# A change to a kernel

A Trainium2 kernel in raw Bass. Each change is traced through the code before it is run; then its result is given, and at the end why.

## The inputs

From the reference program:

~~~python
D_MODEL = 1024
BATCH = 1
SEQ = 256
DEPTH = 2
CHUNK = 64
Q_BLOCK = 128
HEAD_DIM = 64
N_GROUP_HEADS = 4
N_GROUPS = 4
D_MIX = N_GROUPS * N_GROUP_HEADS * HEAD_DIM
EPS = 1e-6
A_HEADS = N_GROUP_HEADS
A_Q_LORA = 192
A_KV_LORA = 128
A_NOPE = 64
A_ROPE = 32
A_V = HEAD_DIM
ROPE_BASE = 10000.0
B_HEADS = N_GROUP_HEADS
B_HALF = HEAD_DIM // 2
B_V = HEAD_DIM
C_HEADS = N_GROUP_HEADS
C_PREV_CHUNKS = 8
C_REL_CLIP = 128
D_HEADS = N_GROUP_HEADS
D_KV_HEADS = 2
D_WINDOW = 128
D_PREV_CHUNKS = D_WINDOW // CHUNK - 1
T5_BUCKETS = 32
T5_MAX_DIST = 128
T5_HEADS = B_HEADS + D_HEADS
PEER_HEADS = 8
PEER_N_KEYS = 128
PEER_EXPERTS = PEER_N_KEYS * PEER_N_KEYS
PEER_D_KEY = 256
PEER_TOPK = 16
PEER_BLOCK = 128
A_COLS = A_Q_LORA + A_KV_LORA + A_ROPE
B_COLS = 3 * B_HEADS * HEAD_DIM
C_COLS = 3 * C_HEADS * HEAD_DIM
D_COLS = D_HEADS * HEAD_DIM + 2 * D_KV_HEADS * HEAD_DIM
P_IN = A_COLS + B_COLS + C_COLS + D_COLS
kernel_name = "hybrid_parallel_heads_peer_encoder"
def setup_inputs(seed: int = 0) -> dict:
    key = jax.random.key(seed)
    ks = jax.random.split(key, 24)
    def nrm(k, shape, scale):
        return jax.random.normal(k, shape, F32) * scale
    def gain(k, shape):
        return 1.0 + 0.02 * jax.random.normal(k, shape, F32)
    return {
        "x": nrm(ks[0], (BATCH, SEQ, D_MODEL), 1.0),
        "norm_mix": gain(ks[1], (DEPTH, D_MODEL)),
        "w_in": nrm(ks[2], (DEPTH, D_MODEL, P_IN), D_MODEL ** -0.5),
        "mla_q_norm": gain(ks[3], (DEPTH, A_Q_LORA)),
        "mla_kv_norm": gain(ks[4], (DEPTH, A_KV_LORA)),
        "w_uq": nrm(ks[5], (DEPTH, A_Q_LORA, A_HEADS * (A_NOPE + A_ROPE)), A_Q_LORA ** -0.5),
        "w_ukv": nrm(ks[6], (DEPTH, A_KV_LORA, A_HEADS * (A_NOPE + A_V)), A_KV_LORA ** -0.5),
        "qkn_a": gain(ks[7], (DEPTH, 2, A_NOPE + A_ROPE)),
        "qkn_b": gain(ks[8], (DEPTH, 2, B_HALF)),
        "diff_lambda": nrm(ks[9], (DEPTH, 4, B_HALF), 0.1),
        "qkn_c": gain(ks[10], (DEPTH, 2, HEAD_DIM)),
        "relpos_c": nrm(ks[11], (DEPTH, C_HEADS, 2 * C_REL_CLIP + 1), 0.1),
        "qkn_d": gain(ks[12], (DEPTH, 2, HEAD_DIM)),
        "sinks_d": nrm(ks[13], (DEPTH, D_HEADS), 0.5),
        "t5_bias": nrm(ks[14], (T5_BUCKETS, T5_HEADS), 0.1),
        "norm_out": gain(ks[15], (DEPTH, D_MIX)),
        "w_out": nrm(ks[16], (DEPTH, D_MIX, D_MODEL), D_MIX ** -0.5),
        "norm_ffn": gain(ks[17], (DEPTH, D_MODEL)),
        "peer_wq": nrm(ks[18], (DEPTH, D_MODEL, PEER_HEADS * PEER_D_KEY), D_MODEL ** -0.5),
        "peer_keys": nrm(ks[19], (DEPTH, PEER_HEADS, 2, PEER_N_KEYS, PEER_D_KEY // 2), (PEER_D_KEY // 2) ** -0.5),
        "peer_u": nrm(ks[20], (DEPTH, PEER_EXPERTS, D_MODEL), D_MODEL ** -0.5),
        "peer_v": nrm(ks[21], (DEPTH, PEER_EXPERTS, D_MODEL), PEER_HEADS ** -0.5),
    }
def setup_inputs(seed=0):
    import zlib
    import numpy as np
    out = dict(_drawn_inputs(seed))
    spreads = {}
    factors = {'mla_q_norm': 3.414, 'qkn_b': 2.897, 'qkn_d': 3.008, 'sinks_d': 64.0}
    for name, (base, spread) in spreads.items():
        noise = np.random.default_rng([zlib.crc32(name.encode()), seed]).standard_normal(out[name].shape)
        drawn = base * np.exp(spread * noise) if base else spread * noise
        out[name] = __import__('jax').numpy.asarray(drawn.astype(out[name].dtype))
    for name, factor in factors.items():
        out[name] = (out[name] * factor).astype(out[name].dtype)
    return out
~~~

## The kernel

This version passes the check below. Parts that the changes do not touch are left out, as marked.

~~~python
from contextlib import ExitStack
import math
import numpy as np
import concourse.bass as bass
from concourse import mybir
F32 = mybir.dt.float32
F32R = mybir.dt.float32r
U32 = mybir.dt.uint32
F16 = mybir.dt.float16
ALU = mybir.AluOpType
ACT = mybir.ActivationFunctionType
X = mybir.AxisListType.X
P = 128
D = 1024
SEQ = 256
NT = SEQ // P
KD = D // P
# ... lines 18 to 21 left out
HD = 64
Q_LORA, KV_LORA, NOPE, ROPE = 192, 128, 64, 32
AQK = NOPE + ROPE
A0, B0, C0, D0, P_IN = 0, 352, 1120, 1888, 2400
KR0 = Q_LORA + KV_LORA
CHUNKS = [(A0, 352, Q_LORA + KV_LORA), (B0, 512, 512), (C0, 512, 512), (D0, 512, 384), (B0 + 512, 256, 0), (C0 + 512, 256, 0)]
NWC = len(CHUNKS)
STATS = [[(0, 1, Q_LORA), (Q_LORA, 1, KV_LORA)], [(0, 16, 32)], [(0, 8, 64)], [(0, 6, 64)]]
NSTAT = 32
PH, NK, TOPK, DK = 8, 128, 16, 128
NSEG = PH * 2
OCT = 8
NO = NK // OCT
NS = 96
DT = SEQ - NS
# ... lines 37 to 47 left out
SPARE_FREE = (4, 4, 8, 8, 8, 8, 8, 16, 16, 16, 16, 16)
USES = NO - QA + 3
FREE_ROWS, LAST_ROW_AT = 12, 118
UBANKS = (1, 3, 4, 5)
YBANKS = (0, 2, 1, 3)
# ... lines 53 to 59 stand in the diff
KORDER = (0, 2, 1, 3, 4, 6, 5, 7)
HK = KD // 2 * P
NSMALL = 24 + 9 + 2 * AQK + P + 4 + 2
NBIAS = 13
def t5_bucket(rel):
# ... lines 65 to 75 left out
    half = ROPE // 2
# ... lines 77 to 133 left out
def over(ap, axis, n):
    a = ap.unsqueeze(axis)
    shape = list(a.shape)
    shape[axis] = n
    return a.broadcast_to(shape)
def build(nc, t, out):
    ctx = ExitStack()
    with ctx:
        ctx.enter_context(nc.allow_non_contiguous_dma(reason="gains laid one to a partition"))
        def sb(name, shape, dt=F32):
            return ctx.enter_context(nc.sbuf_tensor(name, shape, dt))
        def sem(name):
            return ctx.enter_context(nc.semaphore(name))
        x = sb("x", [P, NT, D])
        nat = sb("nat", [P, 4, D])
        with ExitStack() as early:
            fhl, wh, wl = (early.enter_context(nc.sbuf_tensor(name, shape, F32R)) for name, shape in (
                ("fhl", [P, 2, KD, SEQ]), ("wh", [P, 2, KD * P]), ("wl", [P, 2, KD * P])))
        fh, fl = fhl[:, 0, :, :], fhl[:, 1, :, :]
# ... lines 153 to 155 left out
        ident, iota = sb("ident", [P, P]), sb("iota", [P, P])
# ... lines 157 to 159 left out
        root, root2, magic = sb("root", [P, NT, NSTAT]), sb("root2", [P, NT, NSTAT]), sb("magic", [P, NT, NSTAT], U32)
        mhalf = magic[:, :, :].bitcast(F32)
        small = sb("small", [P, NSMALL])
        gain = small[:, 0:24].rearrange("p (u k) -> p u k", u=3)
# ... lines 164 to 173 left out
        ss, ms, rs = sb("ss", [P, NT, NSTAT]), sb("ms", [P, NT, NSTAT]), sb("rs", [P, NT, NSTAT])
        negmax, rsum = sb("negmax", [P, 4, 4]), sb("rsum", [P, 4, 4])
        sinke, rinv = sb("sinke", [P, 4, 4]), sb("rinv", [P, 4, 4])
        rsq = sb("rsq", [P, NT, NSEG])
# ... lines 178 to 184 left out
        ps = ctx.enter_context(nc.psum_tensor("ps", [P, 8, 512], F32))
        def part(col, n):
            return grid[:, col:col + n]
        junk = part(2048, 2048).rearrange("p (t d) -> p t d", t=NT)
        oall = part(2048, 2048).rearrange("p (t h d) -> p t h d", t=NT, h=HEADS)
        win = [part(4096 + KD * sum(w for _, w, _ in CHUNKS[:c]), KD * n).rearrange("p (k n) -> p k n", k=KD)
               for c, (_, n, _) in enumerate(CHUNKS)]
        wout = part(15104, KD * D).rearrange("p (k n) -> p k n", k=KD)
        qt = part(6144, 20 * SEQ).rearrange("p (u t) -> p u t", u=20)
        kt = part(11264, 9 * SEQ).rearrange("p (u t) -> p u t", u=9)
        qka = part(4096, NT * 8 * AQK).rearrange("p (t h d) -> p t h d", t=NT, h=8)
        va = part(5632, NT * 256).rearrange("p (t n) -> p t n", t=NT)
# ... lines 197 to 203 stand in the diff
        scores = part(0, 3 * 512).rearrange("p (b n) -> p b n", b=3)
        pt = [part(1536, 512), part(32192, 512)]
        wq = [part(c, KD * 512).rearrange("p (k n) -> p k n", k=KD) for c in (6144, 10240, 23296, 15104)]
        qst = part(4096, 2 * SEQ).rearrange("p (b t) -> p b t", b=2)
        qsst = part(4608, 2 * SEQ).rearrange("p (b t) -> p b t", b=2)
        sraw = part(27392, 2 * NSEG * NK).rearrange("p (t s k) -> p t s k", t=NT, s=NSEG)
        grid8 = part(0, NK * DT).rearrange("p (q s t) -> p q s t", s=OCT, t=DT)
        gridt = part(0, NK * DT).rearrange("p (j g b k) -> p g b j k", j=NK, b=4, k=GT)
        late = part(NA * DT, NB * DT).rearrange("p (a n) -> p a n", n=OCT * DT)
# ... lines 213 to 221 left out
        keyt = ab[:, :].rearrange("p (s k) -> p s k", s=NSEG)
# ... lines 223 to 230 left out
        xf = part(NK * DT, KD * DT).rearrange("p (k t) -> p k t", k=KD)
# ... lines 232 to 253 left out
        def square_x(tt, half):
            c = slice(half * 512, half * 512 + 512)
            return nc.scalar.activation(junk[:, tt, c], x[:, tt, c], ACT.Square, accum_out=sx[:, half, tt:tt + 1])
        names = {}
        def S(name):
            if name not in names:
                names[name] = sem(name)
            return names[name]
        ld_bias, ld_up, ld_wout, rms_ready = (S(n) for n in ("ld_bias", "ld_up", "ld_wout", "rms_ready"))
        ld_wq = [S(f"ld_wq{c}") for c in range(4)]
        nat_in = [S(f"nat_in{s}") for s in range(OCT)]
# ... lines 265 to 294 stand in the diff
                (NB // OCT, "ones_ready"),
                (3, "picked"),
                (12, "h_ready"),
                (15, "sc_done sc_read negmax_ready probs_ready pt_done pt_ready pv_done o_ready"),
                (16, "ld_bias ld_wout ld_wq0 ld_wq1 ld_wq2 ld_wq3 qp_done qst_ready ks_done sraw_ready wq_high "
                 "wq_rest gain_in"),
                (24, "fh_ready fl_ready"),
# ... lines 302 to 340 left out
            def step(self, ins):
                ins.then_inc(self.s, 1)
                self.n = self.n + 1
                self.eng.wait_ge(self.s, self.n)
# ... lines 345 to 358 left out
        pieces = [(win[c][:, k, :], CHUNKS[c][1]) for c in range(NWC) for k in KORDER]
# ... lines 360 to 362 left out
        TBANK = (0, 2, 1, 3)
        def of_input(n):
            k = KORDER[n]
            return k, ps[:, TBANK[k // 2], k % 2 * SEQ:k % 2 * SEQ + SEQ]
# ... lines 367 to 382 left out
        with nc.Block() as block:
            @block.sync
            def _(sp):
                for l in range(DEPTH):
# ... lines 387 to 438 left out
                    for b in range(NA):
# ... lines 440 to 442 left out
                        elif 4 <= b < 4 + NE:
                            sp.wait_ge(qp_done, past[qp_done] + SPARE_FREE[b - 4])
# ... lines 445 to 452 left out
                    def fetch_oct_v(q):
                        for s in range(OCT):
                            sp.wait_ge(y_done, past[y_done] + q * OCT + (s + 1 - OCT))
                            fetch_v(q, s)
                    if l == DEPTH - 1:
                        loop(sp, 1, NO, fetch_oct_v)
                        for half in range(2):
                            c = slice(half * 512, half * 512 + 512)
                            for tt in range(NT):
                                sp.wait_ge(x_ready, past[x_ready] + (2 * NT + half * NT + tt + 1))
# ... lines 463 to 466 left out
                    else:
                        load_small(l + 1)
                        parts_left = [w for w in WIN_PARTS if w[0] < CHUNKS_IN_V]
                        for q in range(1, NO):
                            for s in range(OCT):
                                sp.wait_ge(y_done, past[y_done] + q * OCT + (s + 1 - OCT))
# ... lines 473 to 479 left out
                        sp.wait_ge(y_done, past[y_done] + NK)
# ... lines 481 to 483 left out
            def _(pool):
                for l in range(DEPTH):
                    past = earlier(l)
                    if l:
                        pool.wait_ge(y_done, past[y_done])
                    for n, (src, w) in enumerate(pieces):
                        if n == NPI + 4:
                            pool.wait_ge(rs0_ready, past[rs0_ready] + 1)
                            for hs in (slice(0, 8), slice(8, HEADS)):
# ... lines 493 to 499 stand in the diff
                        pool.wait_ge(wq_high, past[wq_high] + s + 1)
                        nc.gpsimd.tensor_tensor(wl[:, s % 2, :].rearrange("p (k c) -> p k c", k=KD), wq_seg(s),
                                                wh[:, s % 2, :].bitcast(F32).rearrange("p (k c) -> p k c", k=KD),
                                                ALU.subtract).then_inc(wq_rest, 1)
                    pool.wait_ge(prepped, past[prepped] + 1)
                    nc.gpsimd.dma_start(gain_row, t["ffn_rows"][l]).then_inc(gain_in, 16)
                    def gather(m):
                        if m >= OCT:
                            pool.wait_ge(gath_used, past[gath_used] + m - OCT + 1)
                        if m > NR + FREE_ROWS:
                            pool.wait_ge(y_done, past[y_done] + (m - NR - FREE_ROWS) * LAST_ROW_AT // (NR - 1 - FREE_ROWS))
                        nc.gpsimd.indirect_dma_start(gath[m % OCT], None, u_rows if m < NR else v_rows, bass.IndirectOffsetOnAxis(
                            ap=lists[:, 3, NH + m % NR:NH + m % NR + 1].bitcast(U32), axis=0)).then_inc(gath_in[m % OCT], 16)
                    pool.wait_ge(picked, past[picked] + 2)
                    for m in range(2 * NR):
                        if m == NH:
                            pool.wait_ge(picked, past[picked] + 3)
                        gather(m)
                        if m == NR:
                            nc.gpsimd.memset(yt[:, :, own], 0.0).then_inc(yt_cleared, 1)
            @block.tensor
            def _(pe):
                for l in range(DEPTH):
# ... lines 523 to 525 left out
                    def mm(dst, a, b, first, last):
                        return nc.tensor.matmul(dst, a, b, start=first, stop=last)
                    if l == 0:
                        pe.wait_ge(s_ident, 16)
                    def turn_input(tt, k, src, done, last=NT - 1):
                        c = k % 2 * SEQ + tt * P
                        ins = tr(ps[:, TBANK[k // 2], c:c + P], src)
                        if tt == last and k % 2:
                            ins.then_inc(done, 1)
                    for half in range(2):
                        for tt in range(NT):
                            if l == 0:
                                pe.wait_ge(s_x[half][tt], 16)
                            elif tt == 0:
                                pe.wait_ge(x_ready, past[x_ready] + (half * NT - NT))
                            for k in range(half * 4, half * 4 + 4):
                                turn_input(tt, k, x[:, tt, k * P:k * P + P], xt_done)
                    def keep_busy(bank, n, col=0):
                        for _ in range(n):
                            tr(ps[:, bank, col:col + P], ident[:, :])
                    def piece(n, banks, k, c0=0, fresh=0):
                        w = pieces[n][1]
                        if fresh:
                            pe.wait_ge(fh_ready, past[fh_ready] + fresh)
                        pe.wait_ge(w_high, past[w_high] + n + 1)
                        for i, (a_, w_) in enumerate(((fh, wh4), (fh, wl4), (fl, wh4))):
                            if i == 1:
                                pe.wait_ge(w_rest, past[w_rest] + n + 1)
                            if i == 2 and fresh:
                                pe.wait_ge(fl_ready, past[fl_ready] + fresh)
                            for tt in range(NT):
                                tk = slice(tt * P, (tt + 1) * P)
                                ins = mm(ps[:, banks[tt], c0:c0 + w], a_[:, k, tk], w_[:, n % 4, 0:w], k == 0 and i == 0, k == KORDER[-1] and i == 2)
                        ins.then_inc(w_used, 1)
# ... lines 560 to 572 left out
                    def up_project():
                        pe.wait_ge(cqt_ready, past[cqt_ready] + 1)
                        pe.wait_ge(ld_up, past[ld_up] + 32)
                        for tt in range(NT):
                            tk = slice(tt * P, (tt + 1) * P)
# ... lines 578 to 634 left out
                    def turn(g):
                        kind, tt, ms_ = groups[g]
                        pe.wait_ge(probs_ready, past[probs_ready] + g + 1)
                        if g == 1:
                            pe.wait_ge(h_ready, past[h_ready] + NWC * NT)
# ... lines 640 to 666 left out
                            mix(i - 3)
                    keep_busy(4, WARM_HEADS)
                    for half in range(2):
                        for tt, scaled in ((1, heads_ready), (0, heads0_ready)):
                            pe.wait_ge(scaled, past[scaled] + half + 1)
# ... lines 672 to 689 stand in the diff
                        for tt in range(NT):
                            tk = slice(tt * P, (tt + 1) * P)
                            mm(ps[:, 6 + s % 2, tk], qst[:, s % 2, tk], keyt[:, s, :], True, True)
# ... lines 693 to 725 stand in the diff
                        if b >= 4:
                            pe.wait_ge(act_stored, past[act_stored] + b - 3)
                        for k in range(KD):
                            ins = mm(ps[:, UBANKS[b % 4], 0:DT], slot[:, k * P:(k + 1) * P], xf[:, k, :], k == 0, k == KD - 1)
                        ins.then_inc(prod_done, 1)
                    def product(q, s):
                        pe.wait_ge(nat_in[s], past[nat_in[s]] + q * 16 + 16 * (4 - QA))
                        pe.wait_ge(act_stored, past[act_stored] + q * OCT + (s - 3))
                        for k in range(KD):
                            ins = mm(ps[:, UBANKS[s % 4], 0:DT], slots[s][:, k * P:(k + 1) * P], xf[:, k, :], k == 0, k == KD - 1)
                        ins.then_inc(prod_done, 1)
                    def turn_lists():
# ... lines 738 to 742 left out
                        ins.then_inc(lists_t, 1)
# ... lines 744 to 763 left out
                    def block_v(q, s):
                        pe.wait_ge(nat_in[s], past[nat_in[s]] + q * 16 + 16 * (USES + 1))
                        first, last = isinstance(q, int) and q + s == 0, isinstance(q, int) and q * OCT + s == NK - 1
                        for k in range(KD):
                            ins = mm(block_y(k), slots[s][:, k * P:(k + 1) * P], at(grid8, q, s), first and k % 2 == 0, last and k % 2 == 1)
                            if last and k % 2 and k < KD - 1:
                                ins.then_inc(y_chunk, 1)
                        ins.then_inc(y_done, 1)
# ... lines 772 to 782 left out
                    pe.wait_ge(yt_cleared, past[yt_cleared] + 1)
                    for k in range(KD):
                        if k % 2 == 0:
                            turned_by = (yt_act, yt_dve)[k // 2 % 2]
                            pe.wait_ge(turned_by, past[turned_by] + k // 4 + 1)
                        for tt in range(NT):
                            ins = tr(ps[:, 4 + k // 4 * 2 + tt, k % 4 * P:k % 4 * P + P], yt[:, k, tt * P:tt * P + P])
                        if k % 4 == 3:
                            ins.then_inc(y_turned, 1)
            @block.scalar
            def _(act):
# ... lines 794 to 801 stand in the diff
                                elif l == 0:
                                    act.wait_ge(s_x[half][tt], 16)
                                else:
                                    act.wait_ge(x_ready, past[x_ready])
                                square_x(tt, half).then_inc(xsq_done, 1)
                    def evict(n):
                        c, tt = n // NT, n % NT
                        a, w, nw = CHUNKS[c]
                        src = ps[:, in_bank(c, tt), in_col(c):in_col(c) + w]
                        act.wait_ge(w_used, past[w_used] + (c + 1) * KD)
                        act.wait_ge(rms_ready, past[rms_ready] + 1)
                        if nw:
                            if n >= 2:
                                act.wait_ge(sq_used, past[sq_used] + n - 1)
                            A(hsq[:, n % 2, 0:nw], src[:, 0:nw], ACT.Square, scale=rsx[:, tt, :]).then_inc(hsq_ready, 1)
                        A(h[:, tt, a:a + w], src, ACT.Copy, scale=rsx[:, tt, :]).then_inc(h_ready, 1)
# ... lines 818 to 821 left out
                    def evict_units(g, part_=None):
# ... lines 823 to 827 left out
                        else:
                            dst = qt[0:AQK, 16 + 2 * (g - 6):18 + 2 * (g - 6), :] if g < 8 else kt[0:AQK, 5 + 2 * (g - 8):7 + 2 * (g - 8), :]
# ... lines 830 to 832 left out
                    def turn_y(chunks):
                        for j in (0, 2):
                            act.wait_ge(y_chunk, chunks + j + 1)
                            A(yt[:, 2 * j:2 * j + 2, NS:], y_pair(j), ACT.Copy).then_inc(yt_act, 1)
                    def high_input(u, lo=0, hi=KD):
                        act.wait_ge(pre_small[l], 16)
                        done, before = ((xt_done, 0), (ht_done, 0), (xt_done, 4))[u]
                        for n in range(lo, hi):
                            k, src = of_input(n)
                            act.wait_ge(done, past[done] + before + k // 2 + 1)
                            if n >= 2:
                                act.wait_ge(fl_ready, past[fl_ready] + KD * u + n - 1)
                            A(fh[:, k, :], src, ACT.Copy, scale=gain[:, u, k:k + 1]).then_inc(fh_ready, 1)
                    def high_pieces(a, b):
                        for n in range(a, b):
# ... lines 848 to 853 left out
                            if n >= 4:
                                act.wait_ge(w_used, past[w_used] + n - 3)
                            src, w = pieces[n]
                            A(wh4[:, n % 4, 0:w], src, ACT.Copy).then_inc(w_high, 1)
# ... lines 858 to 893 left out
                    act.wait_ge(gqm_ready, past[gqm_ready] + 1)
# ... lines 895 to 919 left out
                    def turned(g):
# ... lines 921 to 923 left out
                        A(pt[g % 2], ps[:, 3 + g % 3, :], ACT.Copy).then_inc(pt_ready, 1)
                    def root_of(src, dst, n):
                        act.wait_ge(mean_ready, past[mean_ready] + n)
                        A(dst, src, ACT.Sqrt).then_inc(root_ready, 1)
                    def square_heads(tt, need):
                        act.wait_ge(o_ready, past[o_ready] + need)
                        A(osq[:, tt, :, :].rearrange("p h d -> p (h d)"), oall[:, tt, :, :].rearrange("p h d -> p (h d)"), ACT.Square).then_inc(osq_ready, 1)
# ... lines 931 to 943 left out
                    A(osq_bcd, oall[:, 1, 4:HEADS, :], ACT.Square).then_inc(osq_ready, 1)
                    A(lamt[:, 7:8], ones[:, :], ACT.Sqrt)
                    act.wait_ge(o_ready, past[o_ready] + NG)
                    A(osq[:, 1, 0:4, :], oall[:, 1, 0:4, :], ACT.Square).then_inc(osq_ready, 1)
                    root_of(ms[:, :, 0:HEADS], root[:, :, 0:HEADS], 1)
                    high_input(1)
                    high_pieces(NPI + 4, len(pieces))
                    def high_q(s):
# ... lines 952 to 966 stand in the diff
                    for s in range(NSEG):
                        act.wait_ge(qp_done, past[qp_done] + s + 1)
                        if s >= 2:
# ... lines 970 to 975 stand in the diff
                            raw_scores(s - 1)
                    raw_scores(NSEG - 1)
                    def gelu(q, s):
                        act.wait_ge(prod_done, past[prod_done] + q * OCT + (s + 1))
                        A(at(grid8, q, s), ps[:, UBANKS[s % 4], 0:DT], ACT.Gelu_apprx_tanh).then_inc(act_stored, 1)
                    def late_gelu(q, s):
# ... lines 982 to 984 left out
                        A(gelus[:, s % 4, :], ps[:, UBANKS[s % 4], 0:DT], ACT.Gelu_apprx_tanh).then_inc(act_stored, 1)
# ... lines 986 to 1007 left out
                    A(best[:, :, :], best[:, :, :], ACT.Exp).then_inc(wexp_ready, 1)
                    A(lamt[:, 6:7], ones[:, :], ACT.Gelu_apprx_tanh)
                    for s in range(OCT):
                        gelu(QA - 2, s)
                        if s >= 4:
                            A(late[:, s - 4, :], over(ones[:, 0], 1, OCT * DT), ACT.Copy).then_inc(ones_ready, 1)
                    for s in range(OCT):
                        gelu(QA - 1, s)
                        if s < 6:
                            A(late[:, 4 + s, :], over(ones[:, 0], 1, OCT * DT), ACT.Copy).then_inc(ones_ready, 1)
                        if s == 3:
                            act.wait_ge(lists_t, past[lists_t] + 1)
# ... lines 1020 to 1022 left out
                            A(wkt[:, :], ps[:, 7, 0:SEQ], ACT.Copy).then_inc(listt_ready, 1)
                            act.wait_ge(listt_ready, past[listt_ready] + 1)
# ... lines 1025 to 1029 left out
                    act.wait_ge(gath_used, past[gath_used] + NR)
                    A(acts[:, :], dots[:, :], ACT.Gelu_apprx_tanh).then_inc(acts_ready, 1)
# ... lines 1032 to 1034 left out
            def _(dve):
                ch = Chain(dve, dve_chain)
                for l in range(DEPTH):
# ... lines 1038 to 1056 left out
                    def mean_by_root(c, scale, n):
                        m, mh, r, y, y2 = ms[c], mhalf[c], rs[c], root[c], root2[c]
                        v.tensor_scalar(m, ss[c], scale, EPS, ALU.mult, ALU.add).then_inc(mean_ready, 1)
                        dve.wait_ge(mean_ready, past[mean_ready] + n)
                        ch.did(v.tensor_scalar(mh, m, -0.5, None, ALU.mult))
                        dve.wait_ge(root_ready, past[root_ready] + n)
# ... lines 1063 to 1066 left out
                    def mean_ps(w, scales):
                        m, y, u = (a[:, :, 0:w] for a in stat)
                        mh, t_ = ms[:, :, 0:w], root2[:, :, 0:w]
                        for c, (a, b, scale) in enumerate(scales):
                            ins = v.tensor_scalar(m[:, :, a:b], m[:, :, a:b], scale, EPS, ALU.mult, ALU.add)
                        ch.step(ins)
                        ch.step(v.tensor_scalar(u.bitcast(U32), m.bitcast(U32), 1, None, ALU.logical_shift_right))
                        v.tensor_scalar(mh, m, -0.5, None, ALU.mult)
                        ch.step(v.tensor_scalar(y.bitcast(U32), u.bitcast(U32), -1.0, float(0x5f3759df), ALU.mult, ALU.add))
                        for i in range(3):
                            ch.step(v.tensor_tensor(t_, mh, y, ALU.mult))
# ... lines 1078 to 1088 stand in the diff
                                                   op0=ALU.mult, op1=ALU.subtract).then_inc(fl_ready, 1)
                    def mean_x():
                        dve.wait_ge(xsq_done, past[xsq_done] + 2 * 2 * NT)
                        ch.step(v.tensor_tensor(ss[:, :, 0], sx[:, 0, :], sx[:, 1, :], ALU.add))
                        mean_by_root((slice(None), slice(0, NT), slice(0, 1)), 1.0 / D, 2)
                    dve.wait_ge(pre_small[l], 16)
                    rest_input(0)
                    dve.wait_ge(fl_ready, past[fl_ready] + KD)
                    dve.wait_ge(xsq_done, past[xsq_done] + 2 * NT)
                    ch.step(v.tensor_tensor(stat[0][:, :, 0], sx[:, 0, :], sx[:, 1, :], ALU.add))
                    v.tensor_copy(rsx[:, :, :], mean_ps(1, [(0, 1, 1.0 / D)])).then_inc(rms_ready, 1)
# ... lines 1100 to 1103 left out
                    ins.then_inc(gqm_ready, 1)
                    l2 = lam4[:, :, :].rearrange("p (a b) d -> p a b d", b=2)
                    ch.step(v.tensor_tensor(l2[:, :, 0, :], l2[:, :, 0, :], l2[:, :, 1, :], ALU.mult))
                    v.tensor_reduce(lamt[:, 0:2], l2[:, :, 0, :], X, ALU.add).then_inc(lam_ready, 1)
                    def square_sums(c):
                        groups_ = STATS[c]
                        if c:
                            dve.wait_ge(rs_used, past[rs_used] + c)
                        else:
                            dve.wait_ge(rms_ready, past[rms_ready] + 1)
                        for tt in range(NT):
                            n = c * NT + tt
                            dve.wait_ge(hsq_ready, past[hsq_ready] + n + 1)
# ... lines 1117 to 1120 left out
                            ins.then_inc(sq_used, 1)
                    def norm_chunk(c):
# ... lines 1123 to 1125 left out
                        dve.wait_ge(sq_used, past[sq_used] + c * NT + NT)
# ... lines 1127 to 1130 left out
                        dve.wait_ge(h_ready, past[h_ready] + c * NT + NT)
# ... lines 1132 to 1143 left out
                        ins.then_inc(hn_ready, 1)
                        dve.wait_ge(hn_ready, past[hn_ready] + c + 1)
                        dve.sem_inc(rs_used, 1)
# ... lines 1147 to 1193 left out
                    def biased(g):
# ... lines 1195 to 1200 left out
                        src = ps[:, b, 0:m * n]
                        dst = scores[:, b, 0:m * n]
# ... lines 1203 to 1222 left out
                    def mixed(g):
# ... lines 1224 to 1229 left out
                        src = ps[:, 6 + g % 2, 0:m * HD]
# ... lines 1231 to 1238 left out
                        else:
                            h0 = HROW[kind] + ms_[0][3]
                            v.tensor_tensor(oall[:, tt, h0:h0 + m, :], src.rearrange("p (h d) -> p h d", d=HD),
                                            over(rinv[:, b, 0:m], 2, HD), ALU.mult).then_inc(o_ready, 1)
# ... lines 1243 to 1256 left out
                    mean_by_root((slice(None), slice(0, NT), slice(0, HEADS)), 1.0 / HD, 1)
                    ch.step(v.tensor_scalar(rs[:, :, 4:8], rs[:, :, 4:8], lam_init[:, 1:2], None, ALU.mult))
                    dve.sem_inc(rs0_ready, 1)
                    for hs in (slice(0, 8), slice(8, HEADS)):
                        v.tensor_tensor(oall[:, 1, hs, :], oall[:, 1, hs, :], over(rs[:, 1, hs], 2, HD), ALU.mult).then_inc(heads_ready, 1)
                    rest_input(1)
# ... lines 1263 to 1280 stand in the diff
                                for tt in range(NT)]
                        ch.before()
                        if 0 in parts:
                            for raw, m, xi, tmp in both:
                                ch.did(v.max(m[:, 0:8], raw))
# ... lines 1286 to 1299 left out
                    r_ss, r_ms, r_y, r_y2, r_u = (w[:, :, 0:NSEG] for w in (ss, ms, root, root2, magic))
# ... lines 1301 to 1311 left out
                    def scaled_values():
                        ch.did(v.tensor_copy(itf, iti.bitcast(U32)))
                        v.tensor_tensor(vt, vt, over(rsq[:, :, :].rearrange("p t s -> p (t s)"), 2, TOPK), ALU.mult).then_inc(prepped, 1)
# ... lines 1315 to 1337 left out
                    def decode(g, i):
# ... lines 1339 to 1353 left out
                        if i == 5:
                            ch.did(v.tensor_tensor(same_b.rearrange("p c k m -> p (c k) m"), over(rest_s, 2, TOPK), over(iota_s, 1, 64), ALU.is_equal))
                        if i == 6:
                            ch.did(v.tensor_tensor(same_key, same_b, over(key_s[:, 4 * g:4 * g + 4, :], 2, TOPK), ALU.mult))
                        if i == 7:
                            ch.did(v.tensor_reduce(j_, same_key.rearrange("p c k m -> p (c k) m"), X, ALU.add))
# ... lines 1360 to 1366 stand in the diff
                            root_round(r_y)
# ... lines 1368 to 1373 stand in the diff
                            ch.before()
                            scaled_values()
                        if n == 7:
                            for a in range(4):
                                ch.did(sums(a, TOPK // (a + 1)))
                        if n == 8:
                            for w, src in ((rank_s, rank[:, 0:TOPK - 1]), (width_s, rank[:, TOPK - 1:]), (iota_s, iota[:, 0:TOPK])):
                                ch.did(v.tensor_copy(w, src))
# ... lines 1382 to 1389 left out
                        if n == 30:
                            ch.before()
                            ch.step(v.tensor_copy(esum[:, :], best[:, :, 0]))
                            v.tensor_tensor(best[:, :, :], best[:, :, :], over(esum[:, :], 2, TOPK), ALU.subtract).then_inc(best_shift, 1)
                        if 31 <= n < 63:
                            decode((n - 31) // 8, (n - 31) % 8)
                        if n == 63:
                            dve.wait_ge(wexp_ready, past[wexp_ready] + 1)
# ... lines 1398 to 1400 left out
                            v.tensor_tensor(best[:, :, :], best[:, :, :], over(esum[:, :], 2, TOPK), ALU.mult).then_inc(lists_ready, 1)
# ... lines 1402 to 1407 left out
                        if n == 66:
                            ins.then_inc(picked, 1)
                        if n == 64:
# ... lines 1411 to 1413 left out
                            ins.then_inc(picked, 1)
                        if n == 65:
                            dve.wait_ge(gain_in, past[gain_in] + 16)
                            v.scalar_tensor_tensor(out=xs[own, :], in0=x[own, 0, :], scalar=rs[own, 0, 0:1], in1=gain_row,
                                                   op0=ALU.mult, op1=ALU.mult).then_inc(picked, 1)
# ... lines 1419 to 1423 left out
                    def helped(j):
                        if j:
                            dve.wait_ge(gath_used, past[gath_used] + j * NH)
# ... lines 1427 to 1535 left out
~~~

## The check

Each version is built for the chip and then run in the instruction-level simulator with its race detector on. The run must end, and the outputs must be finite and agree with the reference within bounds. A version can fail by a data race, a semaphore race, a deadlock, NaN or inf, wrong values, a read of memory that it has not written, or a refusal by the build. The simulator fills memory that was never written with NaN and refuses most reads of bytes that still belong to an earlier tile.

## Change 1, to the kernel above

~~~diff
--- before.py
+++ after.py
@@ -53,7 +53,7 @@
 PAIRS = [(a, b) for a in range(TOPK) for b in range(TOPK) if (a + 1) * (b + 1) <= TOPK]
 FIRST = [sum(TOPK // (c + 1) for c in range(a)) for a in range(TOPK)]
 NC = len(PAIRS)
-WARM_HEADS, WARM_X, WARM_MIX = 28, 28, 5
+WARM_HEADS, WARM_MIX = 28, 5
 CHUNKS_IN_V = 1
 WIN_PARTS = [(c, k, sum(n for _, n, _ in CHUNKS[:c]) * KD + (k + 1) * CHUNKS[c][1]) for c in range(NWC) for k in range(KD)]
 NCOMB = NT * PH
@@ -197,7 +197,7 @@
         probs = part(13568, 3 * 512).rearrange("p (b n) -> p b n", b=3)
         osq = part(4096, 2048).rearrange("p (t h d) -> p t h d", t=NT, h=HEADS)
         h = part(23296, NT * P_IN).rearrange("p (t n) -> p t n", t=NT)
-        xn2 = part(4096, NT * D).rearrange("p (t n) -> p t n", t=NT)
+        all_ones, diag, rs_row = part(0, P), part(P, DT), part(512, DT)
         bias = part(28096, 13 * SEQ).rearrange("p (b k) -> p b k", b=13)
         qsq = part(2048, NT * 8 * AQK).rearrange("p (t h d) -> p t h d", t=NT, h=8)
         dqn = part(3584, NT * 256).rearrange("p (t g v d) -> p t g v d", t=NT, g=2, v=2)
@@ -265,30 +265,30 @@
         spare_in = [S(f"spare_in{e}") for e in range(NE)]
         gath_in = [S(f"gath_in{b}") for b in range(OCT)]
         dve_chain = S("dve_chain")
-        (xsq_done, xn_ready, xt_done, w_high, w_rest, w_used, h_ready, hsq_ready, sq_used, gqm_ready, hn_ready, rs_used, kr_ready,
+        (xsq_done, xt_done, w_high, w_rest, w_used, h_ready, hsq_ready, sq_used, gqm_ready, hn_ready, rs_used, kr_ready,
          cqt_done, cqt_ready, up_done, up_copied, qka_ready, tr_done, q_evicted, k_evicted,
          sc_done, sc_read, negmax_ready, probs_ready, pt_done, pt_ready, pv_done, o_ready, osq_ready, heads_ready,
          ht_done, x_ready, fh_ready, fl_ready, qp_done, qst_ready, ks_done, sraw_ready,
          wq_high, wq_rest, xf_ready, prod_done, act_stored,
          prepped, ones_ready, gelu_used,
          lists_ready, best_shift, wexp_ready, lists_t, listt_ready, hots_ready, dist_ready, hota_act, gate_done, gated,
-         y_done, y_chunk, lam_ready, gain_in, picked, gath_used, acts_ready, yt_act, yt_dve, yt_cleared, y_turned, mean_ready, root_ready, rs0_ready, heads0_ready) = (S(n) for n in (
-            "xsq_done xn_ready xt_done w_high w_rest w_used h_ready hsq_ready sq_used gqm_ready hn_ready rs_used kr_ready "
+         y_done, y_chunk, diag_ready, rs_spread, rs_kept, lam_ready, gain_in, picked, gath_used, acts_ready, yt_act, yt_dve, yt_cleared, y_turned, mean_ready, root_ready, rs0_ready, heads0_ready) = (S(n) for n in (
+            "xsq_done xt_done w_high w_rest w_used h_ready hsq_ready sq_used gqm_ready hn_ready rs_used kr_ready "
             "cqt_done cqt_ready up_done up_copied qka_ready tr_done q_evicted k_evicted "
             "sc_done sc_read negmax_ready probs_ready pt_done pt_ready pv_done o_ready osq_ready heads_ready "
             "ht_done x_ready fh_ready fl_ready qp_done qst_ready ks_done sraw_ready "
             "wq_high wq_rest xf_ready prod_done act_stored "
             "prepped ones_ready gelu_used "
             "lists_ready best_shift wexp_ready lists_t listt_ready hots_ready dist_ready hota_act gate_done gated "
-            "y_done y_chunk lam_ready gain_in picked gath_used acts_ready yt_act yt_dve yt_cleared y_turned mean_ready root_ready rs0_ready heads0_ready").split())
+            "y_done y_chunk diag_ready rs_spread rs_kept lam_ready gain_in picked gath_used acts_ready yt_act yt_dve yt_cleared y_turned mean_ready root_ready rs0_ready heads0_ready").split())
         PER_LAYER = {}
         for count, which in (
                 (1, "rms_ready gqm_ready cqt_done cqt_ready qka_ready prepped lists_ready best_shift "
-                 "wexp_ready lists_t listt_ready acts_ready rs0_ready yt_cleared"),
+                 "wexp_ready lists_t listt_ready acts_ready rs0_ready yt_cleared diag_ready rs_spread rs_kept"),
                 (2, "kr_ready up_done up_copied lam_ready y_turned mean_ready root_ready "
                  "heads_ready heads0_ready yt_act yt_dve"),
                 (3, "osq_ready k_evicted y_chunk"),
-                (4, "xn_ready hn_ready rs_used ht_done"),
+                (4, "hn_ready rs_used ht_done"),
                 (7, "q_evicted"),
                 (8, "xsq_done xt_done hsq_ready sq_used x_ready xf_ready"),
                 (10, "tr_done"),
@@ -493,7 +493,6 @@
                                 nc.gpsimd.tensor_tensor(oall[:, 0, hs, :], oall[:, 0, hs, :], over(rs[:, 0, hs], 2, HD), ALU.mult).then_inc(heads0_ready, 1)
                         pool.wait_ge(w_high, past[w_high] + n + 1)
                         nc.gpsimd.tensor_tensor(wl4[:, n % 4, 0:w], src, wh4[:, n % 4, 0:w].bitcast(F32), ALU.subtract).then_inc(w_rest, 1)
-                    pool.wait_ge(xn_ready, past[xn_ready] + 2 * NT)
                     for s in range(NSEG):
                         if s >= 2:
                             pool.wait_ge(qp_done, past[qp_done] + s - 1)
@@ -672,18 +671,19 @@
                             for k in range(half * KD // 2, (half + 1) * KD // 2):
                                 turn_input(tt, k, oall[:, tt, 2 * k:2 * k + 2, :].rearrange("p h d -> p (h d)"), ht_done, 0)
                     pe.wait_ge(o_ready, past[o_ready] + NG)
+                    def turn_x(half):
+                        for tt in range(NT):
+                            pe.wait_ge(x_ready, past[x_ready] + half * NT + tt + 1)
+                            for k in range(half * 4, half * 4 + 4):
+                                turn_input(tt, k, x[:, tt, k * P:k * P + P], xt_done)
                     for half in range(2):
                         for n, k in enumerate(KORDER):
+                            if half and n == KD // 2:
+                                turn_x(0)
                             piece(NPI + half * KD + n, [4 + tt * 2 + half for tt in range(NT)], k, 0, KD + n + 1 if half == 0 else 0)
-                    keep_busy(3, WARM_X)
-                    for half in range(2):
-                        for tt in range(NT):
-                            pe.wait_ge(xn_ready, past[xn_ready] + half * NT + tt + 1)
-                            for k in range(half * 4, half * 4 + 4):
-                                turn_input(tt, k, xn2[:, tt, k * P:k * P + P], xt_done)
                     def key_scores(s):
                         if s == 0:
-                            pe.wait_ge(xf_ready, past[xf_ready] + KD)
+                            pe.wait_ge(xf_ready, past[xf_ready] + 2)
                         pe.wait_ge(qst_ready, past[qst_ready] + s + 1)
                         if s >= 2:
                             pe.wait_ge(sraw_ready, past[sraw_ready] + s - 1)
@@ -693,33 +693,50 @@
                             ins = mm(ps[:, 0, tt * NSEG + s:tt * NSEG + s + 1], qsst[:, s % 2, tk], ones[:, :], True, True)
                         ins.then_inc(ks_done, 1)
                     pe.wait_ge(pre_key[l], 16)
-                    def high_seg(s, k, f):
-                        mm(ps[:, 4 + s % 2, 0:SEQ], wh[:, s % 2, k * DK:(k + 1) * DK], f[:, k, :], k == 0 and f is fh, False)
-                    def rest_seg(s):
+                    def high_seg(s, k, f, last=False):
+                        return mm(ps[:, 4 + s % 2, 0:SEQ], wh[:, s % 2, k * DK:(k + 1) * DK], f[:, k, :], k == 0 and f is fh, last)
+                    def rest_seg(s, ks, last=False):
                         pe.wait_ge(wq_rest, past[wq_rest] + s + 1)
-                        for k in range(KD):
-                            ins = mm(ps[:, 4 + s % 2, 0:SEQ], wl[:, s % 2, k * DK:(k + 1) * DK], fh[:, k, :], False, k == KD - 1)
-                        ins.then_inc(qp_done, 1)
-                    pe.wait_ge(wq_high, past[wq_high] + 2)
-                    for n, k in enumerate(KORDER):
-                        pe.wait_ge(fh_ready, past[fh_ready] + 2 * KD + n + 1)
+                        for k in ks:
+                            ins = mm(ps[:, 4 + s % 2, 0:SEQ], wl[:, s % 2, k * DK:(k + 1) * DK], fh[:, k, :], False, last and k == ks[-1])
+                        return ins
+                    of_half = KORDER[:KD // 2], KORDER[KD // 2:]
+                    for s in range(2):
+                        pe.wait_ge(wq_high, past[wq_high] + s + 1)
+                        for f, done in ((fh, fh_ready), (fl, fl_ready)):
+                            for n, k in enumerate(of_half[0]):
+                                if s == 0:
+                                    pe.wait_ge(done, past[done] + 2 * KD + n + 1)
+                                high_seg(s, k, f)
+                    turn_x(1)
+                    rest_seg(0, of_half[0])
+                    for n, k in enumerate(of_half[1]):
+                        pe.wait_ge(fh_ready, past[fh_ready] + 2 * KD + KD // 2 + n + 1)
                         for s in range(2):
                             high_seg(s, k, fh)
-                        pe.wait_ge(fl_ready, past[fl_ready] + 2 * KD + n + 1)
-                        for s in range(2):
-                            high_seg(s, k, fl)
-                    rest_seg(0)
-                    rest_seg(1)
-                    key_scores(0)
+                    rest_seg(0, of_half[1])
+                    for n, k in enumerate(of_half[1]):
+                        pe.wait_ge(fl_ready, past[fl_ready] + 2 * KD + KD // 2 + n + 1)
+                        ins = high_seg(0, k, fl, n == KD // 2 - 1)
+                    ins.then_inc(qp_done, 1)
+                    for k in of_half[1]:
+                        high_seg(1, k, fl)
+                    rest_seg(1, KORDER, True).then_inc(qp_done, 1)
                     for s in range(2, NSEG):
                         pe.wait_ge(qst_ready, past[qst_ready] + s - 1)
                         pe.wait_ge(wq_high, past[wq_high] + s + 1)
                         for f in (fh, fl):
                             for k in KORDER:
                                 high_seg(s, k, f)
-                        rest_seg(s)
+                        if s == 2:
+                            pe.wait_ge(diag_ready, past[diag_ready] + 1)
+                            mm(ps[:, 7, SEQ:SEQ + DT], all_ones, diag, True, True).then_inc(rs_spread, 1)
+                        rest_seg(s, KORDER, True).then_inc(qp_done, 1)
+                        if s == 2:
+                            key_scores(0)
                         key_scores(s - 1)
                     key_scores(NSEG - 1)
+                    pe.wait_ge(xf_ready, past[xf_ready] + KD)
                     def early_product(b):
                         slot, landed, use, before = place(b)
                         pe.wait_ge(landed, past[landed] + 16 * use + 16)
@@ -794,8 +811,8 @@
                 for l in range(DEPTH):
                     past = earlier(l)
                     A = nc.scalar.activation
-                    def squares_of_x(fresh):
-                        for half in range(2):
+                    def squares_of_x(fresh, halves=(0, 1)):
+                        for half in halves:
                             for tt in range(NT):
                                 if not fresh:
                                     act.wait_ge(x_ready, past[x_ready] + half * NT + tt + 1)
@@ -952,15 +969,19 @@
                         if s % 4 == 0:
                             act.wait_ge(ld_wq[s // 4], past[ld_wq[s // 4]] + 16)
                         if s == 0:
+                            act.wait_ge(w_used, past[w_used] + len(pieces) - 2)
+                        if s == 1:
                             act.wait_ge(w_used, past[w_used] + len(pieces))
                         if s >= 2:
                             act.wait_ge(qp_done, past[qp_done] + s - 1)
                         A(wh[:, s % 2, :].rearrange("p (k c) -> p k c", k=KD), wq_seg(s), ACT.Copy).then_inc(wq_high, 1)
-                    squares_of_x(False)
-                    root_of(ms[:, :, 0], root[:, :, 0], 2)
+                    squares_of_x(False, (0,))
+                    high_input(2, 0, KD // 2)
                     high_q(0)
                     high_q(1)
-                    high_input(2)
+                    squares_of_x(False, (1,))
+                    root_of(ms[:, :, 0], root[:, :, 0], 2)
+                    high_input(2, KD // 2)
                     def raw_scores(s):
                         act.wait_ge(ks_done, past[ks_done] + s + 1)
                         A(sraw[:, :, s, :], ps[:, 6 + s % 2, 0:SEQ].rearrange("p (t k) -> p t k", t=NT), ACT.Copy).then_inc(sraw_ready, 1)
@@ -970,6 +991,9 @@
                             act.wait_ge(ks_done, past[ks_done] + s - 1)
                         A(qst[:, s % 2, :], ps[:, 4 + s % 2, 0:SEQ], ACT.Copy)
                         A(qsst[:, s % 2, :], ps[:, 4 + s % 2, 0:SEQ], ACT.Square).then_inc(qst_ready, 1)
+                        if s == 2:
+                            act.wait_ge(rs_spread, past[rs_spread] + 1)
+                            A(rs_row, ps[:, 7, SEQ:SEQ + DT], ACT.Copy).then_inc(rs_kept, 1)
                         if s + 2 < NSEG:
                             high_q(s + 2)
                         if s:
@@ -1078,11 +1102,8 @@
                             ch.step(v.tensor_tensor(t_, t_, y, ALU.mult))
                             ch.step(v.scalar_tensor_tensor(out=y, in0=t_, scalar=1.5, in1=y, op0=ALU.add, op1=ALU.mult))
                         return y
-                    def normed(dst, tt, half):
-                        c = slice(half * 512, half * 512 + 512)
-                        v.tensor_scalar(dst[:, tt, c], x[:, tt, c], rs[:, tt, 0:1], None, ALU.mult).then_inc(xn_ready, 1)
-                    def rest_input(u):
-                        for n in range(KD):
+                    def rest_input(u, lo=0, hi=KD):
+                        for n in range(lo, hi):
                             k, src = of_input(n)
                             dve.wait_ge(fh_ready, past[fh_ready] + KD * u + n + 1)
                             v.scalar_tensor_tensor(out=fl[:, k, :], in0=src, scalar=gain[:, u, k:k + 1], in1=fh[:, k, :].bitcast(F32),
@@ -1263,18 +1284,22 @@
                     def add_to_x(tt, half, bank):
                         xv = x[:, tt, half * 512:half * 512 + 512]
                         return v.tensor_tensor(xv, xv, ps[:, bank, :], ALU.add)
+                    v.memset(all_ones, 1.0)
                     for half in range(2):
                         dve.wait_ge(w_used, past[w_used] + NPI + KD * (half + 1))
                         for tt in range(NT):
                             add_to_x(tt, half, 4 + tt * 2 + half).then_inc(x_ready, 1)
+                        if half == 0:
+                            rest_input(2, 0, KD // 2)
                     mean_x()
-                    for half in range(2):
-                        for tt in range(NT):
-                            normed(xn2, tt, half)
-                    rest_input(2)
-                    for n in range(KD):
-                        k, src = of_input(n)
-                        v.tensor_scalar(xf[:, k, :], src[:, NS:], gain[:, 2, k:k + 1], None, ALU.mult).then_inc(xf_ready, 1)
+                    v.tensor_scalar(diag[:, 0:P - NS], ident[:, NS:], rs[:, 0, 0:1], None, ALU.mult)
+                    v.tensor_scalar(diag[:, P - NS:], ident[:, :], rs[:, 1, 0:1], None, ALU.mult).then_inc(diag_ready, 1)
+                    ch.step(v.tensor_tensor(rs[:, :, 1], rs[:, :, 0], rs[:, :, 0], ALU.mult))
+                    rest_input(2, KD // 2)
+                    dve.wait_ge(rs_kept, past[rs_kept] + 1)
+                    for k in range(KD):
+                        src = ps[:, TBANK[k // 2], k % 2 * SEQ:k % 2 * SEQ + SEQ]
+                        v.scalar_tensor_tensor(out=xf[:, k, :], in0=src[:, NS:], scalar=gain[:, 2, k:k + 1], in1=rs_row, op0=ALU.mult, op1=ALU.mult).then_inc(xf_ready, 1)
                     def best_keys(s, parts=(0, 1)):
                         dve.wait_ge(sraw_ready, past[sraw_ready] + s + 1)
                         both = [(sraw[:, tt, s, :], vt[:, tt * NSEG + s, :], iti[:, tt * NSEG + s, :].bitcast(U32), less8[:, tt, :])
@@ -1360,7 +1385,7 @@
                     def routing(n):
                         if n == 0:
                             dve.wait_ge(ks_done, past[ks_done] + NSEG)
-                            ch.step(v.tensor_copy(r_ss, ps[:, 0, 0:2 * NSEG].rearrange("p (t s) -> p t s", t=NT)))
+                            ch.step(v.tensor_tensor(r_ss, ps[:, 0, 0:2 * NSEG].rearrange("p (t s) -> p t s", t=NT), over(rs[:, :, 1], 2, NSEG), ALU.mult))
                         if n == 1:
                             root_start()
                         if n == 2:
@@ -1368,6 +1393,7 @@
                         if n == 3:
                             root_round(r_y)
                             root_round(rsq[:, :, :])
+                            ch.step(v.tensor_tensor(rsq[:, :, :], rsq[:, :, :], over(rs[:, :, 0], 2, NSEG), ALU.mult))
                         if n in (4, 5):
                             best_keys(NSEG - 1, (n - 4,))
                         if n == 6:
~~~

### Trace

1. Hunks in order.
- Constants: `WARM_X` goes.
- Views: `xn2` goes. `all_ones` (grid 0..127), `diag` (128..287) and `rs_row` (512..671) appear.
- Semaphores: `xn_ready` goes. `diag_ready`, `rs_spread` and `rs_kept` appear, one per layer.
- Pool: the `xn_ready` wait goes.
- PE: `turn_x(0)` moves inside the second half of the output projection. `key_scores(0)` waits `xf_ready` 2 instead of 8. The first two query segments are split by input half. A `rs_spread` matmul goes into bank 7, columns 256..415. `key_scores(0)` moves after segment 2, and a wait on `xf_ready` 8 precedes the products.
- ACT: squares, `high_input(2)` and `high_q` are reordered. `high_q(0)` waits for two pieces fewer. `rs_row` is copied at s == 2.
- DVE: `rest_input(2)` is split, `diag` and `rs[:, :, 1]` are built, `xf` waits `rs_kept`, and `rs` is folded into `r_ss` and `rsq`.

2. Semaphore totals. `diag_ready`, `rs_spread` and `rs_kept` each get one increment and sit in the count-1 row. `xt_done` gets 2 per `turn_x`, so 4 from the opening and 4 here, which makes the 8 listed. `xf_ready` stays at 8. These agree.

3. Do the views overlap live data? `scores` holds grid 0..1535, and its softmax use precedes the final `o_ready`. The DVE memset comes after the projection setup. `junk` starts at 2048 and `qst` at 4096, so neither meets 0..671. `grid8` starts at 0, but its first products come after PE waits `xf_ready` 8, by which time `rs_row` has been read. That wait closes it.

4. `turn_x(0)` writes banks 0 and 2 (`TBANK[0]`, `TBANK[1]`). Have their old contents been read? Projection half 0 waited `fh_ready` and `fl_ready` up to KD + 8, so every reader of the `of_input` banks has finished. New `fh[:, 0:4]` is written after `xt_done`. PE completes matmuls in program order, so half-1 pieces n = 0..3, which use k = 0, 2, 1, 3, have finished with it. Closed.

5. Is `high_q(0)` safe at `len(pieces) - 2`? With 48 input pieces and 16 output pieces the length is 64. Pieces 62 and 63 use slots 2 and 3, taken as the second half of `wh` (the alias line is left out). `wh[:, 0]` then needs 62 pieces used, which is the new count. `high_q(1)` waits for 64.

6. Query banks: segment 0 writes bank 4 and segment 1 writes bank 5. Projection half 0 used banks 4 and 6, half 1 used 5 and 7. For bank 4, ACT squared `x` half 0 after `x_ready` 2, and then signalled `fh_ready`; that orders its reader first. For bank 5, PE's first loop runs `high_seg(1, ...)` before `turn_x(1)`. Its waits are `wq_high` 2 and, from s == 0, `fh_ready` and `fl_ready` at 2·KD + 4.

7. What does `wq_high` 2 carry? `high_q(1)` waits `w_used` 64 only, and ACT's `squares_of_x(False, (1,))` comes later. `fl_ready` 20 comes from DVE's `rest_input(2, 0, KD // 2)`, before DVE's `add_to_x(0, 1, 5)`. Nothing printed puts that read of bank 5 ahead of PE's `start` write of its columns 0..255. In time, DVE can begin once `w_used` is 64, whereas PE first needs the ACT copy of a whole segment, so the read probably finishes earlier. This is an unordered pair whose actual overlap depends on timing.

8. New matmul: `all_ones` is [128,128], `diag` is [128,160] and the output is 160 fp32 columns of bank 7. Legal, inside one bank. `diag` columns 0..31 take tokens 96..127 and 32..159 take the second tile, matching `src[:, NS:]`. `rs` at index 1 is produced through `ch.step` and is read much later.

9. Arithmetic: queries are now unscaled by 1/rms. `r_ss` is multiplied by rs squared, and `rsq` by rs after its root, so values taken from raw scores regain the factor. Per-token ordering of keys is unchanged by a positive factor. Consistent.

10. Who lets `key_scores(0)` run? PE at s == 2 calls it after `rest_seg(2, ...)` increments `qp_done` to 3. Its first line waits `xf_ready` ≥ 2 in layer 0, where the base is 0. Only DVE's final `xf` loop increments `xf_ready`, and that loop stands behind `dve.wait_ge(rs_kept, past[rs_kept] + 1)`.

11. Who increments `rs_kept`? Only ACT, in iteration s == 2, after `rs_spread`. Running ACT by hand:
- s = 0: `qp_done` ≥ 1, write `qst`, `qst_ready` 1, `high_q(2)`. `if s:` is false.
- s = 1: `qp_done` ≥ 2, `qst_ready` 2, `high_q(3)`, then `raw_scores(0)`. That function waits `ks_done` ≥ 0 + 0 + 1 = 1.
- s = 2 is not reached until `ks_done` is 1. Even if it were reached, `act.wait_ge(ks_done, past[ks_done] + s - 1)` asks for 1 again, ahead of the `rs_row` copy.

12. Could `ks_done` be 1 from elsewhere? The printed code increments it only at the end of `key_scores`, whose first call is `key_scores(0)`. PE gets there: `qst_ready` 1 and `wq_high` 3 are met in iteration 0 of ACT, `diag_ready` needs only `mean_x`, and Pool's `wq_rest` 3 needs `qp_done` 1. PE then stops on `xf_ready` 2.

13. The loop is therefore: ACT waits `ks_done` 1 from PE, PE waits `xf_ready` 2 from DVE, DVE waits `rs_kept` 1 from ACT's next iteration. No increment outside these three queues breaks it. Lowering the count from 8 to 2 does not help, since even the first `xf` chunk follows `rs_kept`.

14. Remaining place: `key_scores(1)` would write bank 7 columns 0..255 with no wait on `rs_kept`, beside ACT's read of bank 7. The cycle stops the program before that.

15. Weighing: the cycle of step 13 is met in layer 0 on every schedule. The bank 5 pair of step 7 lies earlier in program order and could be reported first as a race, but its overlap is a matter of timing. The forecast is a deadlock among ACT, PE and DVE around `rs_kept`, with a race report as the runner-up.

Verdict before the run: it deadlocks (chance of passing: 3 in 100).

### Result

The version failed with a data race.

~~~text
PsumBankConflict: PSUM bank conflict (core 0): PE WRITE(ps) and the earlier DVE READ(ps) both use PSUM bank 5, partitions 0-31, and nothing orders them: the earlier instruction is DVE instruction #251 and engine PE is only synchronized with DVE instructions through #250.
Prior Instruction I-10464 : DVE TensorTensor wait:S[w_used]>=64 out=[dt.float32@x_set+512:[[2048, 128], [1, 512]]] in=[dt.float32@x_set+512:[[2048, 128], [1, 512]], dt.float32@ps_set+2560:[[4096, 128], [1, 512]]] op=AluOpType.add  update:S[x_ready]++1
Current Instruction I-3855 :  PE Matmult wait:S[wq_high]>=2 out=[dt.float32@ps_set+2560:[[4096, 128], [1, 256]]] in=[dt.float32r@fhl_set:[[4096, 128], [1, 256]], dt.float32r@wh_set+1024:[[2048, 128], [1, 128]]] start_tensor_calc=True stop_tensor_calc=False tile_size=(128, 128) tile_position=(0, 0) 
~~~

## Trying a fix

Step 7 found this fault: DVE #251, `x_ready` update 3, against PE's `start` write under `wq_high` 2. PE needs `x_ready` NT + 1 before segment 1. Steps 11 to 13 hold too: ACT must copy `rs_row` before `raw_scores(0)`, hence at s == 1.

~~~diff
--- before.py
+++ after.py
@@ -704,4 +704,6 @@
                     for s in range(2):
                         pe.wait_ge(wq_high, past[wq_high] + s + 1)
+                        if s == 1:
+                            pe.wait_ge(x_ready, past[x_ready] + NT + 1)
                         for f, done in ((fh, fh_ready), (fl, fl_ready)):
                             for n, k in enumerate(of_half[0]):
@@ -992,5 +994,5 @@
                         A(qst[:, s % 2, :], ps[:, 4 + s % 2, 0:SEQ], ACT.Copy)
                         A(qsst[:, s % 2, :], ps[:, 4 + s % 2, 0:SEQ], ACT.Square).then_inc(qst_ready, 1)
-                        if s == 2:
+                        if s == 1:
                             act.wait_ge(rs_spread, past[rs_spread] + 1)
                             A(rs_row, ps[:, 7, SEQ:SEQ + DT], ACT.Copy).then_inc(rs_kept, 1)
~~~

The new PE wait covers the bank 5 read and depends on nothing PE does later. At s == 1, `rs_spread` needs only `qst_ready` 1, `wq_high` 3 and `diag_ready`, all already supplied, so the cycle opens. `key_scores(1)` follows `rs_kept` through `xf_ready` 2, which orders bank 7. No count changes. The remaining risk is left-out code: users of `grid` 0..671, and the unseen end of `root_round` before the new `rsq` product. Chance of passing: 82 in 100.

The patched version passed the check.

The pass confirms that the patched version runs with no race reported and no deadlock, though it was not run on a chip. The patch cures both faults. The wait for `x_ready` NT + 1 covers exactly the bank 5 read. It gives up the overlap of segment 1's first matmuls with that add, and ACT now waits for `rs_spread` before `high_q(3)`. The two hunks were not tested apart.

## Why change 1 failed

The deciding rule, in the message and in the Trainium skill's PSUM page, is bank × quadrant. That page says a TensorE write meeting a VectorE read there raises `PSUM_COLLISION` and can give wrong data. Before the change, PE waited for every `xn_ready`, issued after all the adds. On hardware the fault would matter if the two overlap, or if the write comes first, since both use columns 0..255 of the bank; no chip run shows whether either happens.

The trace in hindsight. Step 7 found the exact pair, but step 15 ranked it behind the deadlock, on the ground that "its overlap is a matter of timing". The checker asks for an ordering. PE meets this write before `turn_x(1)`, while the cycle closes only at `key_scores(0)`, after segment 2. The printed order of PE's code already settled which comes first.

Step 7's timing estimate also assumed that PE's last obstacle is ACT's copy. If `fl_ready` 20 arrives last instead, PE issues one `high_seg(0, k, fl)` and then the bank 5 write, just as DVE turns to the add.

The cycle of steps 10 to 13 stands on the printed waits, though the failing run stopped before it. The patched version removes it with the copy at `s == 1`.

Step 14 is false, however. PE runs `key_scores(0)` before `key_scores(1)`, and its wait for `xf_ready` 2 already orders ACT's read of bank 7 first, through DVE's own wait on `rs_kept`. The patched version relies on that chain.

To carry over. When a change splits work so that PE starts a PSUM bank earlier, find a wait whose count cannot be reached until the bank's readers have finished, directly or through a chain of other waits; a wait that merely allowed a reader to start does not order it. With two faults found, ask whether both accesses of the unordered pair are reached before the deadlock stops their engines, not how probable the overlap looks.
